# A change to a kernel

A Trainium2 kernel in Tile for eight cores. Each change is traced through the code before it is run; then its result is given, and at the end why.

## The inputs

From the reference program:

~~~python
D_MODEL = 1024
BATCH = 1
SEQ = 1024
DEPTH = 1
DEC_BATCH = 1
DEC_SEQ = 512
PAST_LEN = 128
N_HEADS_M = 4
DH_M = 256
W_M = N_HEADS_M * DH_M
CHUNK = 64
N_HEADS_A = 16
N_KV_A = 4
GROUP_A = N_HEADS_A // N_KV_A
DH_A = 64
W_A = N_HEADS_A * DH_A
Q_BLOCK = 128
GRID_W = 64
AXIS_DIM = DH_A // 2
ROPE_THETA = 10000.0
EPS = 1e-6
SPLIT_SIZES = (W_M, W_M, W_M, W_M, W_M, 4 * N_HEADS_M,
               W_A, N_KV_A * DH_A, N_KV_A * DH_A, W_A, D_MODEL, D_MODEL)
N_IN_COLS = sum(SPLIT_SIZES)
kernel_name = "hybrid_mlstm_gqa_axial_encoder"
_drawn_inputs = setup_float32
def setup_float32(seed: int = 0) -> dict:
    key = jax.random.key(0)
    ks = jax.random.split(key, 14)
    nrm = jax.random.normal
    x_prompt = nrm(ks[0], (BATCH, SEQ, D_MODEL), jnp.float32)
    x_sample = nrm(ks[1], (DEC_BATCH, DEC_SEQ, D_MODEL), jnp.float32)
    w_in = nrm(ks[2], (DEPTH, D_MODEL, N_IN_COLS), jnp.float32) * D_MODEL ** -0.5
    ib = 0.1 * nrm(ks[3], (DEPTH, 2, 1, N_HEADS_M), jnp.float32)
    fb = jnp.linspace(3.0, 6.0, N_HEADS_M, dtype=jnp.float32) + 0.1 * nrm(ks[4], (DEPTH, 2, 1, N_HEADS_M), jnp.float32)
    b_if = jnp.concatenate([ib, fb], axis=2)
    norm_pre = 1.0 + 0.05 * nrm(ks[5], (DEPTH, D_MODEL), jnp.float32)
    q_gain = 1.0 + 0.05 * nrm(ks[6], (DEPTH, DH_A), jnp.float32)
    k_gain = 1.0 + 0.05 * nrm(ks[7], (DEPTH, DH_A), jnp.float32)
    w_mo = nrm(ks[8], (DEPTH, W_M, D_MODEL), jnp.float32) * W_M ** -0.5
    w_ao = nrm(ks[9], (DEPTH, W_A, D_MODEL), jnp.float32) * W_A ** -0.5
    w_out = nrm(ks[10], (DEPTH, D_MODEL, D_MODEL), jnp.float32) * D_MODEL ** -0.5
    norm_final = 1.0 + 0.05 * nrm(ks[11], (D_MODEL,), jnp.float32)
    return {"x_prompt": x_prompt, "x_sample": x_sample, "w_in": w_in, "b_if": b_if,
            "norm_pre": norm_pre, "q_gain": q_gain, "k_gain": k_gain, "w_mo": w_mo,
            "w_ao": w_ao, "w_out": w_out, "norm_final": norm_final}
def setup_float32(seed=0):
    import zlib
    import numpy as np
    out = dict(_drawn_inputs(seed))
    spreads = {}
    factors = {'q_gain': 8.0, 'k_gain': 8.0, 'w_ao': 2.946}
    for name, (base, spread) in spreads.items():
        noise = np.random.default_rng([zlib.crc32(name.encode()), seed]).standard_normal(out[name].shape)
        drawn = base * np.exp(spread * noise) if base else spread * noise
        out[name] = __import__('jax').numpy.asarray(drawn.astype(out[name].dtype))
    for name, factor in factors.items():
        out[name] = (out[name] * factor).astype(out[name].dtype)
    return out
def setup_inputs():
    return {k: jnp.asarray(v).astype(jnp.bfloat16) for k, v in setup_float32(0).items()}
~~~

## The kernel

This version passes the check below.

~~~python
import functools
import numpy as np
from concourse import mybir, bass
from concourse.libnrt import (
    TRN2_NUM_CORES_PER_NODE as NODE,
    PhysicalAddress,
    get_dma_mask_from_physical,
    logical_to_physical_core_id,
)
from concourse.kernels.custom_comms.operand import DstId, remote_transfer
BF = mybir.dt.bfloat16
F16 = mybir.dt.float16
F32 = mybir.dt.float32
I32 = mybir.dt.int32
A = mybir.ActivationFunctionType
ALU = mybir.AluOpType
AX = mybir.AxisListType
POOL = mybir.EngineType.Pool
EPS = 1e-6
D = 1024
KT = 8
def input_shard_spec():
    head = ("core_b", "hbm")
    return {
        "x_prompt": (None, ("core_a", "core_b", "hbm"), None),
        "x_sample": (None, "core_a", None),
        "b_if": (None, None, None, head),
        "w_mo": (None, None, head),
        "w_ao": (None, None, head),
    }
@functools.cache
def _phys(par):
    return [logical_to_physical_core_id(l, par, trn_type="TRN2") for l in range(NODE)]
def _targets(arm, ranks, per):
    lg = arm.logical
    base = lg - lg % 8
    ph = _phys(arm.node_id_4 & 1)
    avail = {d: get_dma_mask_from_physical(ph[lg], ph[base + d]) for d in ranks}
    taken, out = 0, {}
    for d in sorted(ranks, key=lambda d: avail[d].bit_count()):
        e = [i for i in range(15, -1, -1) if (avail[d] & ~taken) >> i & 1][:per]
        assert len(e) == per
        m = sum(1 << i for i in e)
        taken |= m
        pa = PhysicalAddress.from_phys(ph[base + d])
        out[d] = (d, DstId(rid=pa.rid, pnc=pa.pnc), m)
    return [out[d] for d in ranks]
def _tables():
    pos = np.arange(1024)
    half = 16
    fr = (10000.0 ** (-np.arange(0, 32, 2, dtype=np.float32) / 32)).astype(np.float32)
    ar = (pos // 64).astype(np.float32)[:, None] * fr[None]
    ac = (pos % 64).astype(np.float32)[:, None] * fr[None]
    c = np.concatenate([np.cos(ar), np.cos(ar), np.cos(ac), np.cos(ac)], 1)
    s = np.concatenate([-np.sin(ar), np.sin(ar), -np.sin(ac), np.sin(ac)], 1)
    rope = np.concatenate([c, s], 1).astype(np.float16)
    i = np.arange(128)
    eye = np.eye(128, dtype=np.float32)
    tri_f = (i[:, None] <= i[None]).astype(np.float32)
    tri_b = (i[:, None] >= i[None]).astype(np.float32)
    cst = np.concatenate([eye, tri_f, tri_b, np.ones((128, 128), np.float32)], 1)
    sel = np.zeros((2, 64, 18), np.float32)
    hfv = np.zeros((2, 128, 2), np.float32)
    for hf in range(2):
        hfv[hf, :, 0] = hf
        hfv[hf, :, 1] = 1 - hf
        for d in range(3):
            row0 = (0, 32, 0 if hf else 32)[d]
            for t in range(6):
                g = hf * 4 + t if t < 4 else 8 + hf * 2 + t - 4
                sel[hf, row0 + g, d * 6 + t] = -1.0
    return rope, cst, sel, hfv
PIECES = ((512, 256, 4), (0, 256, 0), (256, 256, 2))
class Kernel:
    def __init__(self, tc, ins, outs):
        self.tc, self.nc, self.ins, self.outs = tc, tc.nc, ins, outs
    def rsqrt16(self, pool, v, n, tag):
        V = self.nc.vector
        y = pool.tile([128, n], F32, name=tag + "_y")
        z = pool.tile([128, n], F32, name=tag + "_z")
        w = pool.tile([128, n], F32, name=tag + "_w")
        t = pool.tile([128, n], F32, name=tag + "_t")
        i = pool.tile([128, n], I32, name=tag + "_i")
        V.tensor_single_scalar(i[:], v.bitcast(I32), 1, op=ALU.arith_shift_right)
        V.tensor_scalar(y[:].bitcast(I32), i[:], -1.0, float(0x5F3759DF), op0=ALU.mult, op1=ALU.add)
        for src, dst, c in ((y, z, 3.0), (z, w, 12.0)):
            if n == 1:
                V.scalar_tensor_tensor(t[:], src[:], src[:], v, op0=ALU.mult, op1=ALU.mult)
            else:
                V.tensor_tensor(t[:], src[:], src[:], op=ALU.mult)
                V.tensor_tensor(t[:], t[:], v, op=ALU.mult)
            V.scalar_tensor_tensor(dst[:], t[:], c, src[:], op0=ALU.subtract, op1=ALU.mult)
        return w
    def rpow(self, pool, ss, tag, n=1):
        G = self.nc.gpsimd
        v = pool.tile([128, n], F32, name=tag + "_v")
        r = pool.tile([128, n], F32, name=tag + "_r")
        G.tensor_scalar(v[:], ss, EPS, None, op0=ALU.add)
        G.tensor_tensor(r[:], v[:], self.mhalf[:, 0:n], op=ALU.pow)
        return r
    def run(self):
        tc, nc, ins, outs = self.tc, self.nc, self.ins, self.outs
        V, S, G, T = nc.vector, nc.scalar, nc.gpsimd, nc.tensor
        rope, cst, sel, hfv = _tables()
        rope_d = nc.inline_tensor(rope, name="rope_tab")
        cst_d = nc.inline_tensor(cst, name="cst_tab")
        id16_d = nc.inline_tensor(np.eye(128, dtype=np.float16), name="id16_tab")
        hot_d = nc.inline_tensor(np.ascontiguousarray(np.broadcast_to(np.tile(np.eye(4, dtype=np.float32), (1, 4))[:, None], (4, 128, 16))), name="hot_tab")
        hfv_d = nc.inline_tensor(hfv, name="hfv_tab")
        with (
            tc.sbuf_pool(name="const", bufs=1) as P,
            tc.sbuf_pool(name="wts", bufs=4) as WT,
            tc.sbuf_pool(name="work", bufs=2) as W,
            tc.psum_pool(name="pst", bufs=2) as PB,
            tc.psum_pool(name="pmm", bufs=2) as PM,
            tc.psum_pool(name="pacc", bufs=1) as PA,
            tc.tile_pool(name="dram", bufs=1, space=bass.MemoryType.DRAM) as DP,
        ):
            def psum(shape, dt=F32):
                return PM.tile(shape, dt, name="mm", tag="mm")
            def pmx():
                return PB.tile([128, 512], F32, name="pmx", tag="pmx")
            def pst():
                return PB.tile([128, 512], F32, name="pst", tag="pst")
            def acc(shape, dt=F32):
                return PA.tile(shape, dt, name="acc", tag="acc")
            def gt(shape, dt=F32):
                return PA.tile(shape, dt, name="gt", tag="gt")
            def pre(i, shape, dt=F32):
                return PB.tile(shape, dt, name="pre", tag=("pst", "pmx")[i % 2])
            ld = nc.sync.dma_start
            self.mhalf = P.tile([128, 2], F32, name="mhalf")
            G.memset(self.mhalf[:], -0.5)
            warm = P.tile([128, 1], F32, name="warm")
            S.activation(warm[:], self.mhalf[:, 0:1], A.Exp)
            x_sb = [W.tile([128, D], BF, name="x_sb", tag="k2", bufs=3) for _ in range(3)]
            ld(out=x_sb[0][:], in_=ins["x_prompt"][0])
            id16 = P.tile([128, 128], F16, name="id16")
            g8 = P.tile([8, 128], BF, name="g8")
            ld(out=id16[:], in_=id16_d[:, :])
            ld(out=x_sb[1][:], in_=ins["x_sample"][0, 0:128, :])
            ld(out=g8[:], in_=ins["norm_pre"][0].rearrange("(k p) -> k p", p=128))
            ld(out=x_sb[2][:], in_=ins["x_sample"][0, 128:256, :])
            pid = nc.sync.partition_id()
            h = nc.sync.snap(pid % 4)
            hf = nc.sync.snap(pid // 4)
            w_in = ins["w_in"][0].rearrange("(kt p) n -> p kt n", p=128)
            def wtile(name):
                return WT.tile([128, KT, 512], BF, name=name, tag="w")
            wA, wV, wkq, wC, wG = (wtile(n) for n in ("wA", "wV", "wkq", "wC", "wG"))
            wk, wq = wkq[:, :, 0:256], wkq[:, :, 256:512]
            ld(out=wA[:, :, 0:256], in_=w_in[:, :, bass.ds(h * 256 + 5136, 256)])
            ld(out=wA[:, :, 256:320], in_=w_in[:, :, bass.ds(h * 64 + 6160, 64)])
            ld(out=wA[:, :, 320:384], in_=w_in[:, :, bass.ds(h * 64 + 6416, 64)])
            ld(out=wA[:, :, 384:400], in_=w_in[:, :, 5120:5136])
            gains = P.tile([128, 2, 64], BF, name="gains")
            ld(out=gains[:, 0], in_=ins["q_gain"][0].partition_broadcast(128))
            ld(out=gains[:, 1], in_=ins["k_gain"][0].partition_broadcast(128))
            rp = W.tile([128, 6, 128], F16, name="rp", tag="pr")
            ld(out=rp[:, 4:6], in_=rope_d[bass.ds(hf * 256, 256), :].rearrange("(t p) d -> p t d", p=128))
            ld(out=rp[:, 0:4], in_=rope_d[bass.ds(hf * 512, 512), :].rearrange("(t p) d -> p t d", p=128))
            hot = P.tile([128, 16], F32, name="hot")
            ld(out=hot[:], in_=hot_d[bass.ds(h, 1)].rearrange("a p d -> p (a d)"))
            hfs = P.tile([128, 2], F32, name="hfs")
            ld(out=hfs[:], in_=hfv_d[bass.ds(hf, 1)].rearrange("a p d -> p (a d)"))
            bif = P.tile([128, 4], BF, name="bif")
            ld(out=bif[:], in_=ins["b_if"][0].rearrange("a b c -> (a b c)").partition_broadcast(128))
            wam = wtile("wam")
            wao, wmo = wam[:, :, 0:256], wam[:, :, 256:512]
            wout = [wtile("wout0"), wtile("wout1")]
            ident = P.tile([128, 4, 128], F32, name="ident")
            idf, trif, trib, onesm = (ident[:, i] for i in range(4))
            def late_loads():
                ld(out=wV[:, :, 0:256], in_=w_in[:, :, bass.ds(h * 256 + 2048, 256)])
                ld(out=wV[:, :, 256:512], in_=w_in[:, :, bass.ds(h * 256 + 6672, 256)])
                ld(out=ident[:], in_=cst_d[:, :].rearrange("p (a b) -> p a b", a=4))
                ld(out=wk, in_=w_in[:, :, bass.ds(h * 256 + 1024, 256)])
                ld(out=wq, in_=w_in[:, :, bass.ds(h * 256, 256)])
                ld(out=wC[:, :, 0:256], in_=w_in[:, :, bass.ds(h * 256 + 3072, 256)])
                ld(out=wC[:, :, 256:512], in_=w_in[:, :, bass.ds(h * 256 + 4096, 256)])
                ld(out=wG[:, :, 0:256], in_=w_in[:, :, bass.ds(h * 256 + 7696, 256)])
                ld(out=wG[:, :, 256:512], in_=w_in[:, :, bass.ds(h * 256 + 8720, 256)])
                ld(out=wao, in_=ins["w_ao"][0].rearrange("(kt p) n -> p kt n", p=128))
                ld(out=wmo, in_=ins["w_mo"][0].rearrange("(kt p) n -> p kt n", p=128))
                for i in range(2):
                    ld(out=wout[i][:], in_=ins["w_out"][0].rearrange("(kt p) n -> p kt n", p=128)[:, :, i * 512:(i + 1) * 512])
            kT_o = P.tile([128, 2, 768], F16, name="kT_o")
            v_o = P.tile([128, 6, 257], F16, name="v_o")
            ka_o = P.tile([65, 768], F16, name="ka_o")
            va_o = P.tile([128, 6, 65], F16, name="va_o")
            xTp = P.tile([128, 4, KT, 128], F16, name="xTp")
            fins = P.tile([128, 4, D], BF, name="fins")
            finp = P.tile([128, 7, D], BF, name="finp")
            gall = P.tile([128, 2, 24], F32, name="gall")
            gaA = [P.tile([128, 4, 2, 256], BF, name="gaA%d" % i) for i in range(3)]
            gaM = [P.tile([128, 4, 2, 256], BF, name="gaM%d" % i) for i in range(3)]
            mgr_s = P.tile([128, 4, 2, 64], BF, name="mgr_s")
            mgr_p = P.tile([128, 4, 2, 128], BF, name="mgr_p")
            G.memset(ka_o[64:65, :], 64.0)
            kT = P.tile([128, 2, 768], F16, name="kT")
            v_w = P.tile([128, 6, 257], F16, name="v_w")
            kaT = P.tile([65, 768], F16, name="kaT")
            va_w = P.tile([128, 6, 65], F16, name="va_w")
            G.memset(v_w[:, :, 256:257], 1.0)
            G.memset(va_w[:, :, 64:65], 2.0)
            G.memset(kaT[64:65, :], 64.0)
            gown = P.tile([128, 24], F32, name="gown")
            with tc.collective(
                replica_groups=[list(range(8))],
                shared_outs=[xTp[:], kT_o[:], v_o[:], ka_o[:], va_o[:], gall[:], mgr_s[:], mgr_p[:], finp[:], fins[:]] + [x[:] for x in gaA + gaM],
                sems=18,
            ) as cc:
                yo_s, yo_p = self.body(locals())
                pid_a = nc.partition_id()
            with tc.If(pid_a == 0):
                ld(out=outs[1][0, 0:64, :], in_=yo_s[0:64])
                ld(out=outs[1][0, 64:128, :], in_=fins[64:128, 0])
                ld(out=outs[1][0, 128:512, :].rearrange("(a p) d -> p a d", p=128), in_=fins[:, 1:4])
                ld(out=outs[0][0, 0:128, :], in_=yo_p[:])
                for r0, r1 in ((1, 3), (4, 5), (3, 4), (5, 6), (6, 8)):
                    ld(out=outs[0][0, r0 * 128:r1 * 128, :].rearrange("(a p) d -> p a d", p=128), in_=finp[:, r0 - 1:r1 - 1])
    def body(self, env):
        import types
        g = types.SimpleNamespace(**{k: v for k, v in env.items() if k != "self"})
        tc, nc = self.tc, self.nc
        V, S, G, T = nc.vector, nc.scalar, nc.gpsimd, nc.tensor
        P, W, cc = g.P, g.W, g.cc
        psum, pst, pmx, acc, gt, pre = g.psum, g.pst, g.pmx, g.acc, g.gt, g.pre
        mm = T.matmul
        def send(slot, src, dst, dsts, per):
            for arm in tc.SwitchCoreId([POOL], n=NODE):
                r = arm.logical % 8
                tg = _targets(arm, dsts(r), per)
                cc.remote_dma_fused([
                    remote_transfer(dst_ids=[d], dma_engine_mask=m, remote_sem=cc.sems[slot].sem, src=src(dr), dst=dst(r))
                    for dr, d, m in tg
                ])
        def got(slot, inc, buf, ns):
            cc.wait_inc(cc.sems[slot], inc, acquire=[buf], expected_ns=ns)
        pg = acc([128, 8])
        mm(pg[:], g.g8[:], g.id16[0:8, 0:8], start=True, stop=True)
        gcol = P.tile([128, 8], F32, name="gcol")
        V.tensor_copy(gcol[:], pg[:])
        def tables(c, sl, first):
            if first:
                G.tensor_scalar(gsc[:, 0, c], g.gains[:, c], 1.0 / 16, None, op0=ALU.mult)
                for f in range(2):
                    G.tensor_copy(gw[:, c, :, f], gv[:, c, :, 1 - f])
            for i in range(2):
                G.tensor_tensor(cosg[:, i, c, sl], g.rp[:, sl, i * 64:(i + 1) * 64], gsc[:, i, c].unsqueeze(1).to_broadcast([128, sl.stop - sl.start, 64]), op=ALU.mult)
        gsc = W.tile([128, 2, 2, 64], F32, name="gsc", tag="h0")
        gv = gsc[:, 0].rearrange("p c (x f d) -> p c x f d", x=2, f=2)
        gw = gsc[:, 1].rearrange("p c (x f d) -> p c x f d", x=2, f=2)
        cosg = W.tile([128, 2, 2, 6, 64], F32, name="cosg", tag="cg", bufs=1)
        group = lambda r: [r // 4 * 4 + i for i in range(4)]
        xTp = g.xTp
        xTs = P.tile([128, KT, 256], F16, name="xTs")
        ssq = W.tile([128, 3], F32, name="ssq")
        junk = W.tile([128, D], BF, name="junk", tag="sq", bufs=1)
        junk2 = W.tile([128, D], BF, name="junk2", tag="ra")
        with tc.manual_schedule(engines={POOL}):
            S.activation(junk[:], g.x_sb[0][:], A.Square, scale=1.0 / 32, accum_out=ssq[:, 0:1])
            S.activation(junk2[:], g.x_sb[1][:], A.Square, scale=1.0 / 32, accum_out=ssq[:, 1:2])
            S.activation(junk[:], g.x_sb[2][:], A.Square, scale=1.0 / 32, accum_out=ssq[:, 2:3])
            xo = W.tile([128, KT, 128], F16, name="xo", tag="rb")
            rr = [self.rpow(W, ssq[:, i:i + 1], "xr%d" % i) for i in range(3)]
            for i, dst in enumerate((xo[:], xTs[:, :, 0:128], xTs[:, :, 128:256])):
                xs = g.x_sb[i][:].bitcast(F16)
                V.tensor_scalar(xs, g.x_sb[i][:], rr[i][:], None, op0=ALU.mult)
                pt = [pre(j, [128, 4, 128], F16) for j in range(2)]
                for k in range(KT):
                    T.transpose(pt[k % 2][:, k // 2], xs[:, k * 128:(k + 1) * 128], g.id16[:])
                V.tensor_tensor(dst[:, 0:KT:2], pt[0][:], gcol[:, 0:KT:2].unsqueeze(2).to_broadcast([128, 4, 128]), op=ALU.mult)
                for k in range(1, KT, 2):
                    S.mul(dst[:, k], pt[1][:, k // 2], gcol[:, k:k + 1])
                if i == 0:
                    if True:
                        V.tensor_copy(g.wV[:, 0, 0:1], xo[:, 7, 0:1])
                if i == 0:
                    send(15, lambda d: xo[:], lambda r: xTp[:, r % 4], group, 4)
            tables(0, slice(4, 6), True)
            tables(0, slice(0, 4), False)
            tables(1, slice(0, 6), True)
        got(15, 16, xTp[:], 4000)
        g.late_loads()
        def xk(t, k):
            return xTp[:, t, k] if t < 4 else xTs[:, k, (t - 4) * 128:(t - 3) * 128]
        def feat(dst_fn, w, ncol):
            for c in range(ncol):
                for (o, n) in ((0, 512), (512, 256)):
                    ps = psum([128, 512])
                    for k in range(KT):
                        mm(ps[:, 0:n], w[:, k, c * 128:(c + 1) * 128], xTs[:, k] if o else xTp[:, :, k], start=k == 0, stop=k == KT - 1)
                    dst_fn(c, o, n, ps[:, 0:n])
        def tok(t, w, n):
            ps = psum([128, 512])
            for k in range(KT):
                mm(ps[:, 0:n], xk(t, k), w[:, k, 0:n], start=k == 0, stop=k == KT - 1)
            return ps
        qT = W.tile([65, 4, 768], F16, name="qT", tag="qg", bufs=1)
        kvg = W.tile([128, 6, 144], F32, name="kvg", tag="pr")
        def rope(src, n, a, b, c, t):
            def tab(i):
                x = cosg[:, i, c, t]
                return x if len(x.shape) == 3 else x.unsqueeze(1).to_broadcast([128, n, 64])
            V.tensor_tensor(a, src, tab(0), op=ALU.mult)
            sv = src.rearrange("p n (x f d) -> p n x f d", x=2, f=2)
            bv = b.rearrange("p n (x f d) -> p n x f d", x=2, f=2)
            s = cosg[:, 1, c, t]
            for f in range(2):
                if len(s.shape) == 3:
                    st = s.rearrange("p n (x f d) -> p n x f d", x=2, f=2)[:, :, :, f]
                else:
                    st = s.rearrange("p (x f d) -> p x f d", x=2, f=2)[:, :, f].unsqueeze(1).to_broadcast([128, n, 2, 16])
                V.tensor_tensor(bv[:, :, :, f], sv[:, :, :, 1 - f], st, op=ALU.mult)
        def rms16(sq, n, tag):
            ss = W.tile([128, n], F32, name=tag + "_ss")
            V.tensor_reduce(ss[:], sq, axis=AX.X, op=ALU.add)
            V.tensor_scalar(ss[:], ss[:], 1.0 / 64, EPS, op0=ALU.mult, op1=ALU.add)
            return self.rsqrt16(W, ss[:], n, tag)
        for t0 in (4, 0, 2):
            sq = W.tile([128, 8, 64], F32, name="sq", bufs=1)
            ra = W.tile([128, 8, 64], F32, name="ra")
            rb = W.tile([128, 8, 64], F32, name="rb")
            for u in range(2):
                t = t0 + u
                ps = tok(t, g.wA, 400)
                q = ps[:, 0:256].rearrange("p (a d) -> p a d", d=64)
                S.activation(sq[:, 4 * u:4 * u + 4], q, A.Square)
                S.copy(kvg[:, t], ps[:, 256:400])
                rope(q, 4, ra[:, 4 * u:4 * u + 4], rb[:, 4 * u:4 * u + 4], 0, t)
            rq = rms16(sq[:], 8, "rq")
            G.tensor_tensor(ra[:], ra[:], rb[:], op=ALU.add)
            qo = W.tile([128, 8, 64], F16, name="qo")
            V.tensor_tensor(qo[:], ra[:], rq[:].unsqueeze(2).to_broadcast([128, 8, 64]), op=ALU.mult)
            for u in range(2):
                pt = (acc, gt)[u]([64, 4, 128], F16)
                for a in range(4):
                    T.transpose(pt[:, a], qo[:, 4 * u + a], g.id16[:])
                S.copy(qT[0:64, :, (t0 + u) * 128:(t0 + u + 1) * 128], pt[:])
        G.tensor_copy(g.va_w[:, :, 0:64], kvg[:, :, 64:128])
        kraw = kvg[:, :, 0:64]
        ksq = W.tile([128, 6, 64], F32, name="ksq", tag="sq", bufs=1)
        S.activation(ksq[:], kraw, A.Square)
        ka = W.tile([128, 6, 64], F32, name="ka", tag="ra")
        kb = W.tile([128, 6, 64], F32, name="kb", tag="rb")
        rope(kraw, 6, ka[:], kb[:], 1, slice(0, 6))
        rk = rms16(ksq[:], 6, "rk")
        G.tensor_tensor(ka[:], ka[:], kb[:], op=ALU.add)
        ko = W.tile([128, 6, 64], F16, name="ko", tag="qo")
        V.tensor_tensor(ko[:], ka[:], rk[:].unsqueeze(2).to_broadcast([128, 6, 64]), op=ALU.mult)
        pt = gt([64, 6, 128], F16)
        for t in range(6):
            T.transpose(pt[:, t], ko[:, t], g.id16[:])
        S.copy(g.kaT[0:64, :], pt[:].rearrange("p t d -> p (t d)"))
        gsel = W.tile([128, 6, 16], F32, name="gsel", bufs=1)
        V.tensor_tensor(gsel[:], kvg[:, :, 128:144], g.hot[:].unsqueeze(1).to_broadcast([128, 6, 16]), op=ALU.mult)
        gse2 = W.tile([128, 6, 4], F32, name="gse2", bufs=1)
        V.tensor_reduce(gse2[:], gsel[:].rearrange("p t (g h) -> p t g h", h=4), axis=AX.X, op=ALU.add)
        V.tensor_tensor(g.gown[:].rearrange("p (t c) -> p t c", c=4), gse2[:], g.bif[:].unsqueeze(1).to_broadcast([128, 6, 4]), op=ALU.add)
        peer = lambda r: [r ^ 4]
        send(3, lambda d: g.kaT[0:64, :], lambda r: g.ka_o[0:64, :], peer, 8)
        got(3, 8, g.ka_o[:], 4000)
        send(4, lambda d: g.va_w[:], lambda r: g.va_o[:], peer, 8)
        got(4, 8, g.va_o[:], 5000)
        send(0, lambda d: g.gown[:], lambda r: g.gall[:, r // 4], lambda r: [r, r ^ 4], 8)
        got(0, 16, g.gall[:], 5000)
        GG = P.tile([128, 4, 12], F32, name="GG")
        for hv in range(2):
            src = g.gall[:, hv].rearrange("p (t c) -> p c t", c=4)
            V.tensor_copy(GG[:, :, hv * 4:hv * 4 + 4], src[:, :, 0:4])
            V.tensor_copy(GG[:, :, 8 + hv * 2:10 + hv * 2], src[:, :, 4:6])
        ig = GG[:, 0:4:2, :]
        fg = GG[:, 1:4:2, :]
        lf = P.tile([128, 2, 12], F32, name="lf")
        ab = W.tile([128, 2, 12], F32, name="ab")
        V.scalar_tensor_tensor(ab[:], fg, -1.0, fg, op0=ALU.mult, op1=ALU.max)
        S.activation(ab[:], ab[:], A.Exp, scale=-1.0)
        S.activation(ab[:], ab[:], A.Ln, bias=1.0)
        V.scalar_tensor_tensor(lf[:], fg, 0.0, ab[:], op0=ALU.min, op1=ALU.subtract)
        pg2 = gt([128, 2, 2, 12])
        pc, ptt = pg2[:, 0], pg2[:, 1]
        mm(pc[:, 0], g.trif, lf[:, 0], start=True, stop=True)
        mm(pc[:, 1], g.trib, lf[:, 1], start=True, stop=True)
        mm(ptt.rearrange("p a b -> p (a b)"), g.onesm, lf[:].rearrange("p a b -> p (a b)"), start=True, stop=True)
        tot = P.tile([128, 2, 12], F32, name="tot")
        V.tensor_copy(tot[:], ptt)
        inc = P.tile([128, 2, 12], F32, name="inc")
        ones12 = P.tile([128, 12], F32, name="ones12")
        V.memset(ones12[:], 1.0)
        for d in range(2):
            for (o, n) in ((0, 8), (8, 4)):
                sl = slice(o, o + n) if d == 0 else slice(o + n - 1, o - 1 if o else None, -1)
                V.tensor_tensor_scan(inc[:, d, sl], ones12[:, 0:n], tot[:, d, sl], 0.0, op0=ALU.mult, op1=ALU.add)
        V.tensor_tensor(inc[:], inc[:], tot[:], op=ALU.subtract)
        Fc = P.tile([128, 2, 12], F32, name="Fc")
        V.tensor_tensor(Fc[:], inc[:], pc, op=ALU.add)
        u = P.tile([128, 2, 32], F32, name="u")
        V.memset(u[:], 0.0)
        V.tensor_tensor(u[:, :, 0:12], ig, Fc[:], op=ALU.subtract)
        pu = gt([64, 128])
        T.transpose(pu[:], u[:].rearrange("p a b -> p (a b)"), g.idf)
        uT = W.tile([64, 128], F32, name="uT", tag="gch")
        V.tensor_copy(uT[:], pu[:])
        cmx = W.tile([64, 128], F32, name="cmx", tag="gch")
        V.memset(cmx[:], 0.0)
        V.tensor_tensor_scan(cmx[0:12, :], uT[0:12, :], uT[0:12, :], -3.0e38, op0=ALU.max, op1=ALU.max)
        V.tensor_tensor_scan(cmx[32:44, ::-1], uT[32:44, ::-1], uT[32:44, ::-1], -3.0e38, op0=ALU.max, op1=ALU.max)
        tmx = P.tile([64, 1], F32, name="tmx")
        V.memset(tmx[:], 0.0)
        V.tensor_copy(tmx[0:12, :], cmx[0:12, 127:128])
        V.tensor_copy(tmx[32:44, :], cmx[32:44, 0:1])
        pr_ = gt([1, 64])
        mm(pr_[:], tmx[:], g.idf[0:64, 0:64], start=True, stop=True)
        trow = P.tile([1, 64], F32, name="trow")
        V.tensor_copy(trow[:], pr_[:])
        crow = P.tile([1, 64], F32, name="crow")
        V.memset(crow[:], 0.0)
        for (o, n) in ((0, 8), (8, 4)):
            V.tensor_tensor_scan(crow[:, o + 1:o + n], trow[:, o:o + n - 1], trow[:, o:o + n - 1], 0.0, op0=ALU.max, op1=ALU.max)
            b0 = 32 + o
            V.tensor_tensor_scan(crow[:, b0 + n - 2:b0 - 1:-1], trow[:, b0 + n - 1:b0:-1], trow[:, b0 + n - 1:b0:-1], 0.0, op0=ALU.max, op1=ALU.max)
        pcr = gt([64, 1])
        mm(pcr[:], crow[:], g.onesm[0:1, 0:1], start=True, stop=True)
        ccol = P.tile([64, 1], F32, name="ccol")
        V.tensor_copy(ccol[:], pcr[:])
        Mr = W.tile([64, 128], F32, name="Mr", tag="gch")
        V.tensor_scalar(Mr[:], cmx[:], ccol[:], None, op0=ALU.max)
        pm = gt([128, 64])
        T.transpose(pm[:], Mr[:], g.idf[0:64, 0:64])
        mtk = P.tile([128, 2, 12], F32, name="mtk")
        V.tensor_tensor(mtk[:], pm[:].rearrange("p (a b) -> p a b", a=2)[:, :, 0:12], Fc[:], op=ALU.add)
        Mneg = W.tile([64, 128], F32, name="Mneg", tag="gch")
        V.tensor_scalar(Mneg[:], Mr[:], -1.0, None, op0=ALU.mult)
        Md = g.DP.tile([64, 128], F32, name="Md")
        g.ld(out=Md[:], in_=Mneg[:])
        NB = W.tile([128, 3, 768], F32, name="NB", tag="cg", bufs=1)
        for d, row0 in ((0, 0), (1, 32), (2, (1 - g.hf) * 32)):
            for (o, c, off, k) in ((0, 512, 0, 4), (512, 256, 8, 2)):
                g.ld(out=NB[:, d, o:o + c], in_=Md[bass.ds(row0 + off + g.hf * k, k), :].rearrange("a b -> (a b)").partition_broadcast(128))
        def own(dst, src):
            for (o, n, q) in ((0, 4, 0), (8, 2, 4)):
                df = W.tile([128, 2, 4], F32, name="own_d")
                V.tensor_tensor(df[:, :, 0:n], src[:, :, o + n:o + 2 * n], src[:, :, o:o + n], op=ALU.subtract)
                V.scalar_tensor_tensor(dst[:, :, q:q + n], df[:, :, 0:n], g.hfs[:, 0:1], src[:, :, o:o + n], op0=ALU.mult, op1=ALU.add)
        uo = P.tile([128, 2, 6], F32, name="uo")
        own(uo, u)
        mo = P.tile([128, 2, 6], F32, name="mo")
        own(mo, mtk)
        en = P.tile([128, 2, 6], F32, name="en")
        S.activation(en[:], mo[:], A.Exp, scale=-1.0)
        ux = P.tile([128, 6], F32, name="ux")
        for (o, n, q) in ((0, 4, 0), (8, 2, 4)):
            tx = W.tile([128, 4], F32, name="tx")
            V.tensor_scalar(tx[:, 0:n], u[:, 0, o:o + n], g.hfs[:, 0:1], None, op0=ALU.mult)
            V.scalar_tensor_tensor(ux[:, q:q + n], u[:, 1, o + n:o + 2 * n], g.hfs[:, 1:2], tx[:, 0:n], op0=ALU.mult, op1=ALU.add)
        keys, vals = (g.kaT, g.ka_o), (g.va_w, g.va_o)
        attU = W.tile([128, 6, 256], F16, name="attU", bufs=1)
        idb = P.tile([128, 128], BF, name="idb")
        G.tensor_copy(idb[:], g.id16[:])
        def row_max(o, n, nt, a):
            mx = W.tile([128, nt, 2], F32, name="mx%d" % nt)
            for j in range(nt):
                q = qT[0:64, a, o + j * 128:o + (j + 1) * 128]
                if n == 256:
                    ps = pmx()
                    for i in range(2):
                        mm(ps[:, i * n:(i + 1) * n], q, keys[i][0:64, o:o + n], start=True, stop=True)
                    V.reduce_max(mx[:, j, 0:1], ps[:], axis=AX.X)
                else:
                    for i in range(2):
                        ps = pmx()
                        mm(ps[:], q, keys[i][0:64, o:o + n], start=True, stop=True)
                        V.reduce_max(mx[:, j, i:i + 1], ps[:], axis=AX.X)
            nm = W.tile([128, 4], F16, name="nm")
            if n == 512:
                V.tensor_tensor(mx[:, :, 0], mx[:, :, 0], mx[:, :, 1], op=ALU.max)
            V.tensor_scalar(nm[:, 0:nt], mx[:, :, 0], -1.0 / 64, None, op0=ALU.mult)
            pt = pre(1, [128, 512], F16)
            for j in range(nt):
                T.transpose(pt[64:65, j * 128:(j + 1) * 128], nm[:, j:j + 1], g.id16[:])
            V.tensor_copy(qT[64:65, a, o:o + n], pt[64:65, 0:n])
        def attend(o, n, nt, t0, a):
            pr = W.tile([128, 8, 512], F16, name="pr", tag="pr")
            per = 512 // n
            for kp in range(2 * nt // per):
                ps = pst()
                for i in range(per):
                    kt = kp * per + i
                    src = keys[kt // nt]
                    mm(ps[:, i * n:(i + 1) * n], src[0:65, o + (kt % nt) * 128:o + (kt % nt + 1) * 128], qT[0:65, a, o:o + n], start=True, stop=True)
                S.activation(pr[:, kp * per:(kp + 1) * per, 0:n], ps[:].rearrange("p (a b) -> p a b", a=per), A.Exp, scale=0.125)
            po = acc([128, 4, 65])
            for j in range(nt):
                for kt in range(2 * nt):
                    mm(po[:, j], pr[:, kt, j * 128:(j + 1) * 128], vals[kt // nt][:, t0 + kt % nt], start=kt == 0, stop=kt == 2 * nt - 1)
            rd = W.tile([128, 4], F32, name="rd")
            V.reciprocal(rd[:, 0:nt], po[:, 0:nt, 64])
            V.tensor_tensor(attU[:, t0:t0 + nt, a * 64:(a + 1) * 64], po[:, 0:nt, 0:64], rd[:, 0:nt].unsqueeze(2).to_broadcast([128, nt, 64]), op=ALU.mult)
        todo = [(512, 256, 2, 4, a) for a in range(4)] + [(0, 512, 4, 0, a) for a in range(4)]
        row_max(*todo[0][:3], todo[0][4])
        for i, job in enumerate(todo):
            if i + 1 < len(todo):
                row_max(*todo[i + 1][:3], todo[i + 1][4])
            attend(*job)
        gateA = P.tile([128, 6, 256], F16, name="gateA")
        for t in range(6):
            ps = tok(t, g.wV, 512)
            S.copy(g.v_w[:, t, 0:256], ps[:, 0:256])
            th = W.tile([128, 256], F16, name="th", tag="thC")
            S.activation(th[:], ps[:, 256:512], A.Tanh, scale=0.5)
            tz = W.tile([128, 256], F16, name="tz", tag="tzC")
            S.copy(tz[:], ps[:, 256:512])
            G.tensor_scalar(th[:], th[:], 1.0, None, op0=ALU.add)
            G.tensor_tensor(gateA[:, t], tz[:], th[:], op=ALU.mult)
        feat(lambda c, o, n, ps: S.mul(g.kT[:, c, o:o + n], ps, 1.0 / 16), g.wk, 2)
        send(2, lambda d: g.v_w[:], lambda r: g.v_o[:], peer, 8)
        got(2, 8, g.v_o[:], 5000)
        send(1, lambda d: g.kT[:], lambda r: g.kT_o[:], peer, 8)
        got(1, 8, g.kT_o[:], 6000)
        attA = attU[:].bitcast(BF)
        aT = [P.tile([128, 2, 256], BF, name="aT%d" % i) for i in range(3)]
        def to_feat(src, dst, t0):
            pt = pre(1, [128, 2, 2, 128], BF)
            for u in range(2):
                for p in range(2):
                    T.transpose(pt[:, p, u], src[:, t0 + u, p * 128:(p + 1) * 128], idb[:])
            V.tensor_copy(dst[:].rearrange("p c (u d) -> p c u d", u=2), pt[:])
        for i, (_, _, tp) in enumerate(PIECES):
            V.tensor_tensor(attA[:, tp:tp + 2], attU[:, tp:tp + 2], gateA[:, tp:tp + 2], op=ALU.mult)
            to_feat(attA, aT[i], tp)
            send(5 + i, lambda d: aT[i][:], lambda r: g.gaA[i][:, r % 4], group, 4)
            got(5 + i, 16, g.gaA[i][:], 5000)
        xr = [W.tile([128, D], BF, name="xr0", tag="ra"), W.tile([128, D], BF, name="xr1", tag="rb")]
        nf_bc = W.tile([128, D], BF, name="nf_bc", tag="ra")
        g.ld(out=xr[0][:], in_=self.ins["x_prompt"][0])
        g.ld(out=xr[1][0:64], in_=self.ins["x_sample"][0, bass.ds(g.h * 64, 64), :])
        g.ld(out=nf_bc[:], in_=self.ins["norm_final"][:].partition_broadcast(128))
        qmT = P.tile([128, 2, 768], F16, name="qmT")
        feat(lambda c, o, n, ps: S.copy(qmT[:, c, o:o + n], ps), g.wq, 2)
        gateM = P.tile([128, 6, 256], F16, name="gateM")
        for t in (4, 5, 0, 1, 2, 3):
            ps = tok(t, g.wC, 512)
            th = W.tile([128, 512], F16, name="thC")
            S.activation(th[:], ps[:], A.Tanh, scale=0.5)
            tz = W.tile([128, 256], F16, name="tzC")
            S.copy(tz[:], ps[:, 256:512])
            V.scalar_tensor_tensor(tz[:], th[:, 256:512], 1.0, tz[:], op0=ALU.add, op1=ALU.mult)
            V.scalar_tensor_tensor(gateM[:, t], th[:, 0:256], 1.0, tz[:], op0=ALU.add, op1=ALU.mult)
        hM = gateM[:].bitcast(BF)
        mT = [P.tile([128, 2, 256], BF, name="mT%d" % i) for i in range(3)]
        for (o, n, nt, t0) in ((512, 256, 2, 4), (0, 512, 4, 0)):
            own_tag = {} if o else {"tag": "pr"}
            sdx = W.tile([128, nt, n], BF, name="sdx%d" % o, bufs=1 if o else 2, **own_tag)
            ntri = nt * (nt + 1) // 2
            sdt = W.tile([128, 2, ntri * 128], BF, name="sdt%d" % o, bufs=1 if o else 2, **own_tag)
            def tri(d, i, j0, j1):
                base = i * nt - i * (i - 1) // 2 - i if d == 0 else i * (i + 1) // 2
                return sdt[:, d, (base + j0) * 128:(base + j1) * 128]
            for i in range(nt):
                ps = pst()
                for c in range(2):
                    mm(ps[:, 0:n], g.kT[:, c, o + i * 128:o + (i + 1) * 128], qmT[:, c, o:o + n], start=c == 0, stop=c == 1)
                lo, hi = i * 128, i * 128 + 128
                df = W.tile([128, 512], BF, name="Df", tag="D", bufs=4)
                S.activation(df[:, lo:n], NB[:, 0, o + lo:o + n], A.Exp, bias=uo[:, 0, t0 + i:t0 + i + 1])
                G.affine_select(df[:, lo:hi], df[:, lo:hi], pattern=[[1, 128]], compare_op=ALU.is_ge, fill=0.0, base=0, channel_multiplier=-1)
                V.tensor_tensor(tri(0, i, i, nt), ps[:, lo:n], df[:, lo:n], op=ALU.mult)
                db = W.tile([128, 512], BF, name="Db", tag="D", bufs=4)
                S.activation(db[:, 0:hi], NB[:, 1, o:o + hi], A.Exp, bias=uo[:, 1, t0 + i:t0 + i + 1])
                G.affine_select(db[:, lo:hi], db[:, lo:hi], pattern=[[-1, 128]], compare_op=ALU.is_ge, fill=0.0, base=0, channel_multiplier=1)
                V.tensor_tensor(tri(1, i, 0, i + 1), ps[:, 0:hi], db[:, 0:hi], op=ALU.mult)
            for i in range(nt):
                ps = pst()
                for c in range(2):
                    mm(ps[:, 0:n], g.kT_o[:, c, o + i * 128:o + (i + 1) * 128], qmT[:, c, o:o + n], start=c == 0, stop=c == 1)
                dx = W.tile([128, 512], BF, name="Dx", tag="D", bufs=4)
                S.activation(dx[:, 0:n], NB[:, 2, o:o + n], A.Exp, bias=ux[:, t0 + i:t0 + i + 1])
                V.tensor_tensor(sdx[:, i], ps[:, 0:n], dx[:, 0:n], op=ALU.mult)
            for j in range(nt):
                c0 = slice(j * 128, (j + 1) * 128)
                px = pmx()[:, 0:257]
                for i in range(nt):
                    mm(px, sdx[:, i, c0], g.v_o[:, t0 + i], start=i == 0, stop=i == nt - 1)
                pd = [acc([128, 257]), gt([128, 257])]
                for d, rng in ((0, range(0, j + 1)), (1, range(j, nt))):
                    for i in rng:
                        mm(pd[d][:], tri(d, i, j, j + 1), g.v_w[:, t0 + i], start=i == rng[0], stop=i == rng[-1])
                dn = W.tile([128, 2], F32, name="dn")
                dp = W.tile([128, 2], F32, name="dp")
                for d in range(2):
                    V.tensor_copy(dp[:, d:d + 1], pd[d][:, 256:257])
                V.scalar_tensor_tensor(dn[:], g.hfs[:], px[:, 256:257], dp[:], op0=ALU.mult, op1=ALU.add)
                V.scalar_tensor_tensor(dn[:], dn[:], -1.0, dn[:], op0=ALU.mult, op1=ALU.max)
                V.tensor_tensor(dn[:], dn[:], en[:, :, t0 + j], op=ALU.max)
                rc = W.tile([128, 2], F32, name="rc")
                V.reciprocal(rc[:], dn[:])
                rx = W.tile([128, 2], F32, name="rx")
                V.tensor_tensor(rx[:], rc[:], g.hfs[:], op=ALU.mult)
                V.tensor_tensor(rx[:, 0:1], rx[:, 0:1], rx[:, 1:2], op=ALU.add)
                h0 = W.tile([128, 256], F32, name="h0")
                S.mul(h0[:], pd[0][:, 0:256], rc[:, 0:1])
                h1 = W.tile([128, 256], F32, name="h1")
                V.scalar_tensor_tensor(h1[:], pd[1][:, 0:256], rc[:, 1:2], h0[:], op0=ALU.mult, op1=ALU.add)
                h2 = h1
                V.scalar_tensor_tensor(h2[:], px[:, 0:256], rx[:, 0:1], h1[:], op0=ALU.mult, op1=ALU.add)
                V.scalar_tensor_tensor(hM[:, t0 + j], h2[:], 0.25, gateM[:, t0 + j], op0=ALU.mult, op1=ALU.mult)
                for i, (_, _, tp) in enumerate(PIECES):
                    if t0 + j == tp + 1:
                        to_feat(hM, mT[i], tp)
                        send(8 + i, lambda d: mT[i][:], lambda r: g.gaM[i][:, r % 4], group, 4)
                        got(8 + i, 16, g.gaM[i][:], 5000)
        gm = W.tile([128, 4, 768], F16, name="gm", tag="qg", bufs=1)
        feat(lambda c, o, n, ps: S.activation(gm[:, c, o:o + n], ps, A.Tanh, scale=0.5), g.wG, 4)
        def half_project(w, ga, cg, o, n, y):
            ps = psum([128, 2, 256])
            for c in range(2):
                for k in range(KT):
                    mm(ps[:, c], w[:, k, c * 128:(c + 1) * 128], ga[:, k // 2, k % 2], start=k == 0, stop=k == KT - 1)
            V.scalar_tensor_tensor(y, gm[:, cg:cg + 2, o:o + n], 1.0, ps[:], op0=ALU.add, op1=ALU.mult)
        ya = [P.tile([128, 2, 256], F16, name="ya%d" % i) for i in range(3)]
        def project(i):
            o, n, _ = PIECES[i]
            ym = W.tile([128, 2, 256], F16, name="ym")
            half_project(g.wmo, g.gaM[i], 0, o, n, ym[:])
            q = 64 if i == 0 else 128
            mg = W.tile([128, 256 // q, 2, q], BF, name="mg", bufs=3)
            V.tensor_tensor(mg[:].rearrange("p j c t -> p c j t"), ya[i][:].rearrange("p c (j t) -> p c j t", t=q), ym[:].rearrange("p c (j t) -> p c j t", t=q), op=ALU.add)
            if i == 0:
                send(11, lambda d: mg[:, d % 4], lambda r: g.mgr_s[:, r % 4], group, 4)
                got(11, 16, g.mgr_s[:], 4000)
            else:
                ranks = lambda r: [r // 4 * 4 + 2 * (i - 1) + j for j in range(2)]
                send(12, lambda d: mg[:, d % 2], lambda r: g.mgr_p[:, r % 4], ranks, 4)
        def finish(s):
            n, mgr = (128, g.mgr_p) if s == 0 else (64, g.mgr_s)
            y = W.tile([128, 2, D], F32, name="yf", tag="pr")
            yo = W.tile([128, D], BF, name="yo", tag="k2", bufs=3)
            chunks = ((0, 512), (512, 256), (768, 256))
            ss = W.tile([128, 3], F32, name="yss")
            V.memset(ss[:], 1.0)
            for i, (o, c) in enumerate(chunks):
                hs = slice(o, o + c)
                ps = pre(i, [128, 512])
                for k in range(KT):
                    mm(ps[0:n, 0:c], mgr[:, k // 2, k % 2], g.wout[o // 512][:, k, o % 512:o % 512 + c], start=k == 0, stop=k == KT - 1)
                V.scalar_tensor_tensor(y[0:n, 0, hs], ps[0:n, 0:c], 0.5, xr[s][0:n, hs], op0=ALU.mult, op1=ALU.add)
                junk = W.tile([128, D], BF, name="junk", tag="sq", bufs=1)
                S.activation(junk[0:n, hs], y[0:n, 0, hs], A.Square, scale=1.0 / 32, accum_out=ss[0:n, i:i + 1])
                V.tensor_tensor(y[0:n, 1, hs], y[0:n, 0, hs], nf_bc[0:n, hs], op=ALU.mult)
            ms = W.tile([128, 2], F32, name="ms")
            V.scalar_tensor_tensor(ms[:, 0:1], ss[:, 0:1], EPS, ss[:, 1:2], op0=ALU.add, op1=ALU.add)
            V.tensor_tensor(ms[:, 0:1], ms[:, 0:1], ss[:, 2:3], op=ALU.add)
            G.tensor_tensor(ms[:, 1:2], ms[:, 0:1], self.mhalf[:, 0:1], op=ALU.pow)
            V.tensor_scalar(yo[0:n, 0:640], y[0:n, 1, 0:640], ms[0:n, 1:2], None, op0=ALU.mult)
            S.mul(yo[0:n, 640:D], y[0:n, 1, 640:D], ms[0:n, 1:2])
            return yo
        def ship(s, yo):
            n = 128 if s == 0 else 64
            slots = {1: 14, 2: 14, 4: 14, 3: 16, 5: 16, 6: 17, 7: 17} if s == 0 else dict.fromkeys(range(1, 8), 13)
            for arm in tc.SwitchCoreId([POOL], n=NODE):
                r_ = arm.logical % 8
                if r_ == 0:
                    if s == 1:
                        cc.wait_inc(cc.sems[13], 56, acquire=[g.fins[:]])
                    else:
                        cc.wait_inc(cc.sems[14], 24, acquire=[g.finp[:, 0:2], g.finp[:, 3:4]])
                        cc.wait_inc(cc.sems[16], 16, acquire=[g.finp[:, 2:3], g.finp[:, 4:5]])
                        cc.wait_inc(cc.sems[17], 16, acquire=[g.finp[:, 5:7]])
                else:
                    (_, d, m), = _targets(arm, [0], 8)
                    dst = g.finp[:, r_ - 1] if s == 0 else g.fins[r_ % 2 * 64:r_ % 2 * 64 + 64, r_ // 2]
                    cc.remote_dma_fused([remote_transfer(dst_ids=[d], dma_engine_mask=m, remote_sem=cc.sems[slots[r_]].sem, src=yo[0:n], dst=dst)])
        def project_a(i):
            half_project(g.wao, g.gaA[i], 2, PIECES[i][0], 256, ya[i][:])
        project_a(0)
        project(0)
        project_a(1)
        project_a(2)
        yo_s = finish(1)
        project(1)
        project(2)
        got(12, 16, g.mgr_p[:], 4000)
        ship(1, yo_s)
        yo_p = finish(0)
        ship(0, yo_p)
        return yo_s, yo_p
def kernel(tc, ins, outs):
    Kernel(tc, ins, outs).run()
~~~

## The check

Each version is built for the chip and then run in the instruction-level simulator with its race detector on. The run must end, and the outputs must be finite and agree with the reference within bounds. A version can fail by a data race, a semaphore race, a deadlock, NaN or inf, wrong values, a read of memory that it has not written, or a refusal by the build. The simulator fills memory that was never written with NaN and refuses most reads of bytes that still belong to an earlier tile. Tile gives a tile its slot at its first write; tiles of one tag take their slots in the order in which the code first writes them, while other ready work may be reordered; a deadlock over slots is found when the kernel is built.

## Change 1, to the kernel above

~~~diff
--- before.py
+++ after.py
@@ -158,7 +158,6 @@
             ld(out=gains[:, 1], in_=ins["k_gain"][0].partition_broadcast(128))
             rp = W.tile([128, 6, 128], F16, name="rp", tag="pr")
             ld(out=rp[:, 4:6], in_=rope_d[bass.ds(hf * 256, 256), :].rearrange("(t p) d -> p t d", p=128))
-            ld(out=rp[:, 0:4], in_=rope_d[bass.ds(hf * 512, 512), :].rearrange("(t p) d -> p t d", p=128))
             hot = P.tile([128, 16], F32, name="hot")
             ld(out=hot[:], in_=hot_d[bass.ds(h, 1)].rearrange("a p d -> p (a d)"))
             hfs = P.tile([128, 2], F32, name="hfs")
@@ -258,25 +257,29 @@
         ssq = W.tile([128, 3], F32, name="ssq")
         junk = W.tile([128, D], BF, name="junk", tag="sq", bufs=1)
         junk2 = W.tile([128, D], BF, name="junk2", tag="ra")
-        with tc.manual_schedule(engines={POOL}):
+        with tc.manual_schedule(engines={POOL, mybir.EngineType.DVE}):
             S.activation(junk[:], g.x_sb[0][:], A.Square, scale=1.0 / 32, accum_out=ssq[:, 0:1])
             S.activation(junk2[:], g.x_sb[1][:], A.Square, scale=1.0 / 32, accum_out=ssq[:, 1:2])
             S.activation(junk[:], g.x_sb[2][:], A.Square, scale=1.0 / 32, accum_out=ssq[:, 2:3])
             xo = W.tile([128, KT, 128], F16, name="xo", tag="rb")
             rr = [self.rpow(W, ssq[:, i:i + 1], "xr%d" % i) for i in range(3)]
-            for i, dst in enumerate((xo[:], xTs[:, :, 0:128], xTs[:, :, 128:256])):
-                xs = g.x_sb[i][:].bitcast(F16)
-                V.tensor_scalar(xs, g.x_sb[i][:], rr[i][:], None, op0=ALU.mult)
+            dsts = (xo[:], xTs[:, :, 0:128], xTs[:, :, 128:256])
+            xs = [x[:].bitcast(F16) for x in g.x_sb]
+            def scale(i):
+                V.tensor_scalar(xs[i], g.x_sb[i][:], rr[i][:], None, op0=ALU.mult)
+            scale(0)
+            for i in range(3):
                 pt = [pre(j, [128, 4, 128], F16) for j in range(2)]
                 for k in range(KT):
-                    T.transpose(pt[k % 2][:, k // 2], xs[:, k * 128:(k + 1) * 128], g.id16[:])
-                V.tensor_tensor(dst[:, 0:KT:2], pt[0][:], gcol[:, 0:KT:2].unsqueeze(2).to_broadcast([128, 4, 128]), op=ALU.mult)
+                    T.transpose(pt[k % 2][:, k // 2], xs[i][:, k * 128:(k + 1) * 128], g.id16[:])
+                if i < 2:
+                    scale(i + 1)
+                V.tensor_tensor(dsts[i][:, 0:KT:2], pt[0][:], gcol[:, 0:KT:2].unsqueeze(2).to_broadcast([128, 4, 128]), op=ALU.mult)
                 for k in range(1, KT, 2):
-                    S.mul(dst[:, k], pt[1][:, k // 2], gcol[:, k:k + 1])
+                    S.mul(dsts[i][:, k], pt[1][:, k // 2], gcol[:, k:k + 1])
                 if i == 0:
-                    if True:
-                        V.tensor_copy(g.wV[:, 0, 0:1], xo[:, 7, 0:1])
-                if i == 0:
+                    V.tensor_copy(g.rp[:, 0, 0:1], xo[:, 6, 0:1])
+                    g.ld(out=g.rp[:, 0:4], in_=g.rope_d[bass.ds(g.hf * 512, 512), :].rearrange("(t p) d -> p t d", p=128))
                     send(15, lambda d: xo[:], lambda r: xTp[:, r % 4], group, 4)
             tables(0, slice(4, 6), True)
             tables(0, slice(0, 4), False)
@@ -298,6 +301,7 @@
                 mm(ps[:, 0:n], xk(t, k), w[:, k, 0:n], start=k == 0, stop=k == KT - 1)
             return ps
         qT = W.tile([65, 4, 768], F16, name="qT", tag="qg", bufs=1)
+        G.memset(qT[64:65], 0.0)
         kvg = W.tile([128, 6, 144], F32, name="kvg", tag="pr")
         def rope(src, n, a, b, c, t):
             def tab(i):
@@ -461,16 +465,16 @@
         def row_max(o, n, nt, a):
             mx = W.tile([128, nt, 2], F32, name="mx%d" % nt)
             for j in range(nt):
-                q = qT[0:64, a, o + j * 128:o + (j + 1) * 128]
+                q = qT[0:65, a, o + j * 128:o + (j + 1) * 128]
                 if n == 256:
                     ps = pmx()
                     for i in range(2):
-                        mm(ps[:, i * n:(i + 1) * n], q, keys[i][0:64, o:o + n], start=True, stop=True)
+                        mm(ps[:, i * n:(i + 1) * n], q, keys[i][0:65, o:o + n], start=True, stop=True)
                     V.reduce_max(mx[:, j, 0:1], ps[:], axis=AX.X)
                 else:
                     for i in range(2):
                         ps = pmx()
-                        mm(ps[:], q, keys[i][0:64, o:o + n], start=True, stop=True)
+                        mm(ps[:], q, keys[i][0:65, o:o + n], start=True, stop=True)
                         V.reduce_max(mx[:, j, i:i + 1], ps[:], axis=AX.X)
             nm = W.tile([128, 4], F16, name="nm")
             if n == 512:
@@ -612,20 +616,23 @@
                         got(8 + i, 16, g.gaM[i][:], 5000)
         gm = W.tile([128, 4, 768], F16, name="gm", tag="qg", bufs=1)
         feat(lambda c, o, n, ps: S.activation(gm[:, c, o:o + n], ps, A.Tanh, scale=0.5), g.wG, 4)
-        def half_project(w, ga, cg, o, n, y):
-            ps = psum([128, 2, 256])
+        def half_project(w, ga, cg, o, n, y, then=None):
             for c in range(2):
+                ps = psum([128, 512])
                 for k in range(KT):
-                    mm(ps[:, c], w[:, k, c * 128:(c + 1) * 128], ga[:, k // 2, k % 2], start=k == 0, stop=k == KT - 1)
-            V.scalar_tensor_tensor(y, gm[:, cg:cg + 2, o:o + n], 1.0, ps[:], op0=ALU.add, op1=ALU.mult)
+                    mm(ps[:, 0:n], w[:, k, c * 128:(c + 1) * 128], ga[:, k // 2, k % 2], start=k == 0, stop=k == KT - 1)
+                V.scalar_tensor_tensor(y[:, c], gm[:, cg + c, o:o + n], 1.0, ps[:, 0:n], op0=ALU.add, op1=ALU.mult)
+                if then:
+                    then(c)
         ya = [P.tile([128, 2, 256], F16, name="ya%d" % i) for i in range(3)]
         def project(i):
             o, n, _ = PIECES[i]
             ym = W.tile([128, 2, 256], F16, name="ym")
-            half_project(g.wmo, g.gaM[i], 0, o, n, ym[:])
             q = 64 if i == 0 else 128
             mg = W.tile([128, 256 // q, 2, q], BF, name="mg", bufs=3)
-            V.tensor_tensor(mg[:].rearrange("p j c t -> p c j t"), ya[i][:].rearrange("p c (j t) -> p c j t", t=q), ym[:].rearrange("p c (j t) -> p c j t", t=q), op=ALU.add)
+            def add(c):
+                V.tensor_tensor(mg[:, :, c], ya[i][:, c].rearrange("p (j t) -> p j t", t=q), ym[:, c].rearrange("p (j t) -> p j t", t=q), op=ALU.add)
+            half_project(g.wmo, g.gaM[i], 0, o, n, ym, add)
             if i == 0:
                 send(11, lambda d: mg[:, d % 4], lambda r: g.mgr_s[:, r % 4], group, 4)
                 got(11, 16, g.mgr_s[:], 4000)
@@ -672,7 +679,7 @@
                     dst = g.finp[:, r_ - 1] if s == 0 else g.fins[r_ % 2 * 64:r_ % 2 * 64 + 64, r_ // 2]
                     cc.remote_dma_fused([remote_transfer(dst_ids=[d], dma_engine_mask=m, remote_sem=cc.sems[slots[r_]].sem, src=yo[0:n], dst=dst)])
         def project_a(i):
-            half_project(g.wao, g.gaA[i], 2, PIECES[i][0], 256, ya[i][:])
+            half_project(g.wao, g.gaA[i], 2, PIECES[i][0], 256, ya[i])
         project_a(0)
         project(0)
         project_a(1)
~~~

### Trace

1. The hunks in order.
 - `run`: the load of `rp[:, 0:4]` leaves the opening loads; `rp` keeps tag `pr` (2 slots) and its first write, the load of `rp[:, 4:6]`.
 - `body`, opening: DVE joins `manual_schedule`; scaling becomes `scale(i)`, issued one trip ahead; the one-element copy into `wV` becomes one into `rp[:, 0, 0:1]`, followed by the moved load.
 - `qT`: a Pool memset of row 64, tag `qg`, one slot.
 - `row_max`: both operands grow from 64 to 65 rows.
 - `half_project`: one PSUM tile per `c` (tag `mm`, 2 slots) and a callback.
 - `project`: the sum into `mg` is split by `c`; `project_a` hands over the tile.

2. Moved load: names and bytes. `body` receives `locals()` from `run`, so `g.rope_d`, `g.hf`, `g.rp` and `g.ld` all exist; `hf` is snapped on sync, and `ld` is `nc.sync.dma_start`, so the register belongs to the issuing engine. The destination is [128,4,128] F16, and the source is 512 rows of 128 columns, as before. The copy writes column 0 of row-tile 0; the load then overwrites that byte range. Could the copy land after the load and leave a scaled input in the cosine table? The load comes later in program order and writes the same tile, so Tile puts a wait on the DVE copy before it. The copy reads `xo[:, 6, 0:1]`; index 6 is even and is written by `dsts[0][:, 0:KT:2]`, which is two DVE instructions earlier at most. The Trainium skill warns that DVE's drain alone does not make such a read safe; here the tracked dependency supplies the semaphore.

3. First readers of `rp[:, 0:4]`: `tables(0, slice(0, 4), False)` and `tables(1, slice(0, 6), True)`, both written after the load in the program, so both wait for its completion. `tables(0, slice(4, 6), True)` touches only the part loaded in `run`. No read precedes its write.

4. Does the wait of SP for DVE close a cycle? The copy needs `scale(0)`, the transposes of trip 0, `scale(1)` (ahead of it on DVE) and the evacuation. Those need `x_sb[0]`, `x_sb[1]`, `id16` and `g8`, all loaded at the top with no waits on DVE. Nothing that DVE needs here sits behind the moved load on SP.

5. The gate on `wV` is gone. What went with it: `wV` was first written by the copy, so its load waited for `xo`. Now the first write is `ld(out=wV[:, :, 0:256]...)`. Tag `w` has 4 slots; the first writes still run `wA`, `wV`, `wkq`, `wC`, then `wG`, which needs `wA` released. Could the load of `wG` be queued on SP ahead of the load of `rp`, and block it? `wA` is released after the six `tok(t, g.wA, 400)` calls; with 2 `mm` slots the later calls need `rope` to read `cosg`, which needs all of `tables`, hence the `rp` load. So the slot for `wG` only comes free after the `rp` load has been scheduled. Earlier loads of `wV`, `wkq`, `wC` wait for no slot. No value depended on the gate, since the load overwrote the copied element.

6. DVE order by hand: `scale(0)`; trip 0: `scale(1)`, evacuate `pt[0]`, copy to `rp`; trip 1: `scale(2)`, evacuate; trip 2: evacuate. PSUM tags `pst` and `pmx` have 2 slots each: trip 0 takes slot 0, trip 1 slot 1, trip 2 slot 0 again after the trip-0 evacuation by V and the four `S.mul`. The evacuation of trip 0 stands before everything of trip 2 on DVE. `scale(1)` waits for `rr[1]`, made on Pool from `ssq[:, 1:2]`; the Pool order is the three `rpow` pairs, then `send`, then tables. `send` needs `xo`, whose odd half comes from ScalarE and even half from DVE; neither waits for Pool work after `send`. The order has no cycle.

7. Does `scale(i + 1)` overwrite something still read? It writes `x_sb[i+1]` in place, a different tile from the one being transposed; its Square reader feeds `ssq`, which feeds `rr[i+1]`, so that read is over. `gcol` is written before the block. Each `rr[i]` is a [128,1] F32 with its own tag (`xr0_r`, `xr1_r`, `xr2_r`).

8. `qT` row 64. The memset covers [1, 4, 768] at partition 64, in SBUF, legal for Pool; `ka_o[64:65, :]` is another memset of that form. It is the first write of the first `qg` tile, so the slot is free; `gm` comes much later. `S.copy(qT[0:64, ...])` touches other partitions.

9. Row 64 at the moment `row_max` reads it: is it zero, or already `nm`? Jobs are (512,256) for a = 0..3, then (0,512) for a = 0..3. For (512, a=0), the reads cover columns 512..767 of a = 0; afterwards `V.tensor_copy(qT[64:65, a, o:o + n], ...)` writes exactly these. The next call reads a = 1, still zero. Middle: (0, a=0) reads columns 0..511, which the earlier write at 512..767 did not touch. Last: (0, a=3), likewise untouched. Every region is read as zero first, then written once. The extra term is 0 × 64 = 0: `kaT[64:65]` and `ka_o[64:65]` were both set to 64.0, and the remote write goes to `ka_o[0:64, :]` alone. The scores and the maximum are unchanged, with no NaN.

10. Are the 65-row operands legal? Both start at partition 0 with 65 partitions, and `attend` issues the same contraction length. Output sizes remain 256 or 512 fp32, within a bank.

11. `half_project`: `psum([128, 512])` is 2 KiB, one bank, the size that [128,2,256] had. c = 0 takes one `mm` slot, c = 1 the other; each group has its own `start`/`stop`, in different banks. The third allocation waits for the first DVE read, which precedes it in program order. `gm[:, cg + c, o:o + n]`, `ps[:, 0:n]` and `y[:, c]` are all [128, 256] because n is 256 in all `PIECES`. One operand is PSUM, which satisfies the rule of at most one.

12. `add(c)`: for i = 0, q = 64, `mg` is [128,4,2,64], `mg[:, :, c]` is [128,4,64]; the sources rearrange 256 to 4×64. For i = 1 and 2, q = 128 gives [128,2,128]. `ym` is the tile, indexed `ym[:, c]` after `y[:, c]` was written for that c. Both halves are in `mg` before `half_project` returns, and `send` reads it afterwards. `ya[i]` was filled by `project_a(i)` earlier: the calls run 0, 0, 1, 2, then `project(1)`, `project(2)`. The three `mg` tiles have three slots. No semaphore count is altered.

13. Weighing. The inner workings of `manual_schedule` with DVE are not printed; the printed order has no cycle. The riskiest new access is the 65-row read of `qT` before `nm` exists, and `G.memset(qT[64:65], 0.0)` closes it, with each (a, o) range read before its single write. The copy into `rp` is closed by the load after it. The forecast is that the version passes.

Verdict before the run: it passes the check (chance of passing: 88 in 100).

### Result

The version passed the check.

## Why change 1 passed

A near version read memory that it had not written, or went out of bounds:

~~~text
concourse.bass_interp.WorkerFailure: Worker process crashed during simulation: 1 (exit code 1), 2 (exit code 1), 6 (exit code 1), 7 (exit code 1)
Worker 1 raised RuntimeError: Attempt to read data for sbuf tensor rp_142 (id: 19) accessed memory that's partially uninitialized
(The other workers' errors are in this exception's `raised`, and on stderr.)
~~~

From that version to this one:

~~~diff
--- before.py
+++ after.py
@@ -171,5 +171,4 @@
             idf, trif, trib, onesm = (ident[:, i] for i in range(4))
             def late_loads():
-                ld(out=rp[:, 0:4], in_=rope_d[bass.ds(hf * 512, 512), :].rearrange("(t p) d -> p t d", p=128))
                 ld(out=wV[:, :, 0:256], in_=w_in[:, :, bass.ds(h * 256 + 2048, 256)])
                 ld(out=wV[:, :, 256:512], in_=w_in[:, :, bass.ds(h * 256 + 6672, 256)])
@@ -281,4 +280,5 @@
                 if i == 0:
                     V.tensor_copy(g.rp[:, 0, 0:1], xo[:, 6, 0:1])
+                    g.ld(out=g.rp[:, 0:4], in_=g.rope_d[bass.ds(g.hf * 512, 512), :].rearrange("(t p) d -> p t d", p=128))
                     send(15, lambda d: xo[:], lambda r: xTp[:, r % 4], group, 4)
             tables(0, slice(4, 6), True)
~~~

The place where the near version broke is the load of `rp[:, 0:4]`, which the change takes out of the opening loads. The first readers of those rows are `tables(0, slice(0, 4), False)` and `tables(1, slice(0, 6), True)`. In this version `g.ld(out=g.rp[:, 0:4], ...)` is written inside trip `i == 0`, before both calls, so Tile makes them wait for the load. It also follows `V.tensor_copy(g.rp[:, 0, 0:1], xo[:, 6, 0:1])`, so it replaces the element that the copy put there.

The near version had the same load inside `late_loads`, and `g.late_loads()` is called after `got(15, ...)`, later than every `tables` call. The readers then had no earlier load to depend on: only `rp[:, 4:6]` and column 0 of row-tile 0 had been written. Worker 1's message names `rp_142` and says "partially uninitialized"; the reading instruction is not named, and is likely in `tables(0, slice(0, 4), False)`.

The deciding rule follows from the code's order and Tile's tracked dependencies: a read is tied to writes traced before it, and a load traced later cannot supply it. In the original kernel the load stood among the opening loads.

On a chip. No chip run of this version is shown, and a pass in the simulator leaves that open.

The trace in hindsight. Step 3 decided it: "both written after the load in the program", which is exactly what the near version lacked. Step 5 contains a false phrase: `cosg`, "which needs all of `tables`". The `wA` trips call `rope` with c = 0, so they need only the two `tables(0, ...)` calls; `tables(1, ...)` fills c = 1, read later for `kraw`. The conclusion survives, because the calls for t = 0 to 3 use the part filled from `rp[:, 0:4]`. Step 13 ranks the 65-row `qT` read as riskiest, while the near run broke at `rp`; no run shown tests the `qT` read without its memset. The pass settles, for the simulator, the doubt about DVE inside `manual_schedule`, whose inner workings are left out.

To carry over. When a load is moved later in a Tile kernel, find the first instruction in program order that reads those bytes and check that the load is still written before it; a small write to the same tile does not cover the rest.
